# A change to a kernel

A Trainium2 kernel in raw Bass. Each change is traced through the code before it is run; then its result is given, and at the end why.

## The inputs

From the reference program:

~~~python
D_MODEL = 1024
BATCH = 1
SEQ = 256
DEPTH = 2
HEAD_DIM = 64
N_MIXERS = 4
GROUP_HEADS = D_MODEL // HEAD_DIM // N_MIXERS
GROUP_WIDTH = GROUP_HEADS * HEAD_DIM
MIX_WIDTH = N_MIXERS * GROUP_WIDTH
MLA_Q_RANK = 256
MLA_KV_RANK = 128
MLA_NOPE = 64
MLA_ROPE = 32
MLA_V = HEAD_DIM
DIL_CONFIGS = ((128, 1), (512, 4), (2048, 16))
DIFF_QK = HEAD_DIM // 2
DIFF_V = HEAD_DIM
D_FF_DENSE = 2816
N_EXPERTS = 8
TOP_K = 2
D_FF_EXPERT = 3584
N_DENSE = (DEPTH + 1) // 2
N_MOE = DEPTH // 2
ROPE_THETA = 10000.0
NORM_EPS = 1e-6
BLOCK = 128
NEG_INF = -1e30
IN_SIZES = (MLA_Q_RANK, MLA_KV_RANK, MLA_ROPE,
            GROUP_WIDTH, GROUP_WIDTH, GROUP_WIDTH,
            GROUP_WIDTH, GROUP_WIDTH, GROUP_WIDTH, GROUP_HEADS,
            GROUP_WIDTH, GROUP_WIDTH, GROUP_WIDTH)
IN_WIDTH = 2724
kernel_name = 'hybrid_parallel_group_decoder'
_drawn_inputs = setup_inputs
def setup_inputs(seed: int = 0) -> dict:
    key = jax.random.key(seed)
    ks = jax.random.split(key, 24)
    gain = lambda k, shape: 1.0 + _normal(k, shape, 0.01)
    return {
        'x': _normal(ks[0], (BATCH, SEQ, D_MODEL), 1.0),
        'g_mix': gain(ks[1], (DEPTH, D_MODEL)),
        'w_in': _normal(ks[2], (DEPTH, D_MODEL, IN_WIDTH), D_MODEL ** -0.5),
        'b_forget': _normal(ks[3], (DEPTH, GROUP_HEADS), 0.1),
        'g_q_lat': gain(ks[4], (DEPTH, MLA_Q_RANK)),
        'g_kv_lat': gain(ks[5], (DEPTH, MLA_KV_RANK)),
        'w_uq': _normal(ks[6], (DEPTH, MLA_Q_RANK, GROUP_HEADS * (MLA_NOPE + MLA_ROPE)), MLA_Q_RANK ** -0.5),
        'w_ukv': _normal(ks[7], (DEPTH, MLA_KV_RANK, GROUP_HEADS * (MLA_NOPE + MLA_V)), MLA_KV_RANK ** -0.5),
        'lambda_q1': _normal(ks[8], (DEPTH, DIFF_QK), 0.1),
        'lambda_k1': _normal(ks[9], (DEPTH, DIFF_QK), 0.1),
        'lambda_q2': _normal(ks[10], (DEPTH, DIFF_QK), 0.1),
        'lambda_k2': _normal(ks[11], (DEPTH, DIFF_QK), 0.1),
        'g_diff_sub': gain(ks[12], (DEPTH, DIFF_V)),
        'w_out': _normal(ks[13], (DEPTH, MIX_WIDTH, D_MODEL), MIX_WIDTH ** -0.5),
        'g_ffn': gain(ks[14], (DEPTH, D_MODEL)),
        'w_ffn_gate': _normal(ks[15], (N_DENSE, D_MODEL, D_FF_DENSE), D_MODEL ** -0.5),
        'w_ffn_up': _normal(ks[16], (N_DENSE, D_MODEL, D_FF_DENSE), D_MODEL ** -0.5),
        'w_ffn_down': _normal(ks[17], (N_DENSE, D_FF_DENSE, D_MODEL), D_FF_DENSE ** -0.5),
        'w_router': _normal(ks[18], (N_MOE, D_MODEL, N_EXPERTS), D_MODEL ** -0.5),
        'w_exp_gate': _normal(ks[19], (N_MOE, N_EXPERTS, D_MODEL, D_FF_EXPERT), D_MODEL ** -0.5),
        'w_exp_up': _normal(ks[20], (N_MOE, N_EXPERTS, D_MODEL, D_FF_EXPERT), D_MODEL ** -0.5),
        'w_exp_down': _normal(ks[21], (N_MOE, N_EXPERTS, D_FF_EXPERT, D_MODEL), D_FF_EXPERT ** -0.5),
        'g_final': gain(ks[22], (D_MODEL,)),
    }
def setup_inputs(seed=0):
    import zlib
    import numpy as np
    out = dict(_drawn_inputs(seed))
    spreads = {}
    factors = {'g_mix': 3.965,
     'g_q_lat': 8.0,
     'g_kv_lat': 8.0,
     'g_diff_sub': 16.034,
     'g_final': 31.929,
     'g_ffn': 5.279}
    for name, (base, spread) in spreads.items():
        noise = np.random.default_rng([zlib.crc32(name.encode()), seed]).standard_normal(out[name].shape)
        drawn = base * np.exp(spread * noise) if base else spread * noise
        out[name] = jnp.asarray(drawn.astype(out[name].dtype))
    for name, factor in factors.items():
        out[name] = (out[name] * factor).astype(out[name].dtype)
    return out
~~~

## The kernel

This version passes the check below. Parts that the changes do not touch are left out, as marked.

~~~python
import math
from contextlib import ExitStack
import concourse.bass as bass
import numpy as np
from concourse import mybir
F32 = mybir.dt.float32
F32R = mybir.dt.float32r
I32 = mybir.dt.int32
U32 = mybir.dt.uint32
ALU = mybir.AluOpType
ACT = mybir.ActivationFunctionType
AX = mybir.AxisListType
P = 128
D_MODEL, SEQ, DEPTH = 1024, 256, 2
TILES = SEQ // P
KC = D_MODEL // P
HEADS, HEAD_DIM = 4, 64
# ... lines 18 to 22 left out
D_FF, D_FF_EXPERT, EXPERTS = 2816, 3584, 8
# ... lines 24 to 28 left out
QB, KB_, VB = 416, 672, 928
QCOL, KCOL, VCOL, FCOL = 1184, 1440, 1696, 1952
QD, KD, VD = 1956, 2212, 2468
Z_COLS = ((0, 416), (QD, VD), (VD, IN_WIDTH), (QB, VB), (VB, KCOL), (KCOL, FCOL))
NZ = len(Z_COLS)
RING = 7
SLOT = 4096
FW = 512
FF_STEPS = -(-D_FF // FW)
EX_STEPS = D_FF_EXPERT // FW
EX_CHUNKS = 3 * EX_STEPS
assert EX_CHUNKS % RING == 0
SLOTS = 128
ROUNDS = -(-SEQ // SLOTS)
ITEMS = EXPERTS * ROUNDS
JOBS = (("D", 0, 8, 0, 128), ("D", 1, 4, 0, 256), ("D", 1, 4, 4, 256), ("A", 0, 4, 0, 128),
        ("A", 1, 4, 0, 256), ("B", 0, 4, 0, 128), ("B", 1, 4, 0, 256), ("C", 0, 4, 0, 128),
        ("C", 1, 4, 0, 256))
NJ = len(JOBS)
# ... lines 48 to 63 stand in the diff
         "Y0": (15, 16), "YB": (17,), "YC": (18, 19)}
# ... lines 65 to 71 left out
    g, _, n, _, _ = JOBS[k]
# ... lines 73 to 76 left out
    g, _, n, _, nk = JOBS[k]
# ... lines 78 to 83 left out
CONST = {}
# ... lines 85 to 88 left out
    parts = [
        ("ident", np.eye(P)),
        ("causal", np.where(d1 >= 0, 0.0, NEG)),
        ("dilated", np.where(count > 0, np.log(np.maximum(count, 1)), NEG)),
        ("tri", (p <= np.arange(P)[None, :]).astype(float)),
        ("ones", np.ones((P, P))),
# ... lines 95 to 100 left out
    for half in (16, 32):
# ... lines 102 to 106 left out
    at = 0
    for name, a in parts:
        CONST[name] = (at, a.shape[1])
        at += a.shape[1]
    return np.ascontiguousarray(np.concatenate([a for _, a in parts], axis=1).astype(np.float32))
CONSTANTS = _constants()
ALL = slice(None)
def plan_chunks(w):
    chunks = []
# ... lines 116 to 144 left out
        at = order.index(("u", j))
        for what, n in (("silu", at), ("act", at + 1), ("parts", at + 2)):
# ... lines 147 to 158 left out
FF_UNITS = 3 * D_FF // P
FF_BASE = MIX_UNITS
# ... lines 161 to 163 left out
FF_AT = L_CHUNKS
# ... lines 165 to 167 left out
SPLIT_DOWN = 2
# ... lines 169 to 174 stand in the diff
def mixer_unit(l, j):
# ... lines 176 to 178 left out
FF_UNIT = {c: FF_BASE + sum(ff_quarters(s) for _, s in ff_order(FF_STEPS)[:i]) for i, c in enumerate(ff_order(FF_STEPS))}
# ... lines 180 to 188 left out
def chunk_slot(n):
    return SLOT_OF[n] if n < EX_AT else EX_SLOTS[(n - EX_AT) % RING]
def units_through(n):
    if FF_AT <= n < L1_AT:
        kind, s = ff_order(FF_STEPS)[n - FF_AT]
# ... lines 194 to 198 left out
def build(nc, w, out):
    chunks = plan_chunks(w)
# ... lines 201 to 206 stand in the diff
    for c in range(EX_CHUNKS):
# ... lines 208 to 210 left out
    with ExitStack() as ctx:
        def sb(name, shape, dt=F32):
            return ctx.enter_context(nc.sbuf_tensor(name, shape, dt))
        def sem(name):
            return ctx.enter_context(nc.semaphore(name))
        ps = ctx.enter_context(nc.psum_tensor("ps", [P, 8, 512], F32))
        mixer_mem = ExitStack()
        def mx(name, shape, dt=F32):
            return mixer_mem.enter_context(nc.sbuf_tensor(name, shape, dt))
        ring_a = sb("ring_a", [P, RING_A, SLOT])
        split = sb("split", [P, UNITS, 2, 1024], F32R)
        hTs = sb("hTs", [P, 2, KC, SEQ], F32R)
        x = sb("x", [P, TILES, D_MODEL])
        hn = sb("hn", [P, TILES, D_MODEL])
        y = hn
        hT = sb("hT", [P, KC, SEQ])
        yTs = hTs
        const = sb("const", [P, CONSTANTS.shape[1]])
# ... lines 229 to 235 left out
        neg_lam = sb("neg_lam", [P, DEPTH])
        w_r = sb("w_r", [P, KC, EXPERTS])
        g_row = sb("g_row", [P, D_MODEL])
        sumsq = sb("sumsq", [P, 6, TILES])
        rstd = sb("rstd", [P, 6, TILES])
        half_neg = sb("half_neg", [P, 8])
        empty_i = sb("empty_i", [P, 3 * EXPERTS], U32)
        meta = sb("meta", [P, ROUNDS, EXPERTS, 3], U32)
        neg_max = sb("neg_max", [P, NJ, 8])
        row_sum = sb("row_sum", [P, NJ, 8])
        row_inv = sb("row_inv", [P, NJ, 8])
# ... lines 247 to 268 left out
        E = mx("E", [P, 2, 1024])
# ... lines 270 to 275 left out
        acts = sb("acts", [P, 2, 4 * SEQ], F32R)
# ... lines 277 to 294 left out
        slots_d = nc.dram_tensor("slot_rows", (ROUNDS * SLOTS * EXPERTS, 3), U32).ap()
        def cst(name):
            a, n = CONST[name]
            return const[:, a:a + n]
# ... lines 299 to 304 stand in the diff
        slot_in = [sem(f"slot_in{i}") for i in range(RING)]
        sq_done = sem("sq_done")
        rstd_done = sem("rstd_done")
        hn_done = sem("hn_done")
        hT_ps = sem("hT_ps")
        hT_done = sem("hT_done")
        x_done = sem("x_done")
# ... lines 312 to 337 left out
        comb_done = per_layer("comb_done")
# ... lines 339 to 346 left out
        hi_done = sem("hi_done")
        lo_done = sem("lo_done")
        unit_done = sem("unit_done")
        hTh_done = sem("hTh_done")
        hTl_done = sem("hTl_done")
# ... lines 352 to 355 left out
        ff_ps = sem("ff_ps")
        logit_ps, top_done, route_exp, chosen_done = sem("logit_ps"), sem("top_done"), sem("route_exp"), sem("chosen_done")
        rank_ps, count_ps, count_done = sem("rank_ps"), sem("count_ps"), sem("count_done")
        grow_in = sem("grow_in")
        empty_done, empty_out = sem("empty_done"), sem("empty_out")
# ... lines 361 to 382 left out
        def gains(n):
            a = GAIN_AT["g_ffn" if n % 2 else "g_mix"] + (n // 2) * KC
            return g_cols[:, a:a + KC]
        def bc(ap, axis, shape):
            return ap.unsqueeze(axis).to_broadcast(shape)
# ... lines 388 to 399 left out
        def slot_view(n, first, shape):
            a, b = shape
            return slot_buf(n)[:, first:first + a * b].rearrange("p (a b) -> p a b", a=a)
# ... lines 403 to 406 left out
        def ex_unit(u, cols=1024):
            return split[:, u % UNITS, 0, 0:cols], split[:, u % UNITS, 1, 0:cols]
# ... lines 409 to 419 left out
        def xcols(h):
            return slice(h * 512, (h + 1) * 512)
# ... lines 422 to 429 left out
        def _(sp):
            def slot_free(n):
# ... lines 432 to 436 left out
                if before:
# ... lines 438 to 440 left out
                    else:
                        sp.wait_ge(lo_done, units_through(m))
            def load(n):
                slot_free(n)
                for first, shape, cols, src in chunks[n]:
                    sp.dma_start(slot_view(n, first, shape)[:, :, cols], src).then_inc(slot_in[chunk_slot(n)], 16)
# ... lines 447 to 453 stand in the diff
            for l in range(DEPTH):
# ... lines 455 to 459 left out
            assert 16 * len(first) == FIRST_IN
# ... lines 461 to 467 stand in the diff
            for i, name in enumerate(("lambda_q1", "lambda_k1", "lambda_q2", "lambda_k2")):
# ... lines 469 to 479 left out
            def expert_chunk(i, e, c):
                n = EX_AT + c
                if c < RING:
                    slot_free(n)
                sp.wait_ge(lo_done, i * EX_UNITS + (EX_BASE + 4 * (c - RING + 1)))
                kind, s = ff_order(EX_STEPS)[c % EX_CHUNKS]
                if kind == "d":
                    dst = slot_view(n, 0, (4, D_MODEL))
                    src = down_w[:, bass.ds(e * FQ + 4 * s, 4), :]
                else:
                    dst = slot_view(n, 0, (KC, FW))
                    src = (gate_w if kind == "g" else up_w)[:, bass.ds(e * KC, KC), s * FW:(s + 1) * FW]
                sp.dma_start(dst, src).then_inc(slot_in[chunk_slot(n)], 16)
# ... lines 493 to 517 left out
        def _(pool):
            links = [0]
            def link(ins):
                links[0] += 1
                ins.then_inc(pool_c, 1)
                pool.wait_ge(pool_c, links[0])
# ... lines 524 to 530 left out
            def rope_b_tile(l, t):
# ... lines 532 to 539 left out
                pool.tensor_tensor(v, a, b, ALU.add).then_inc(rope_b[l], 1)
            def mixer(l):
                norm(2 * l)
                pool.wait_ge(lat_sq[l], 1)
                link(pool.tensor_scalar(lat_r[:, :, 0], lat_ss[:, :, 0], 1.0 / Q_RANK, EPS, ALU.mult, ALU.add))
# ... lines 545 to 550 stand in the diff
# ... lines 551 to 559 left out
            def token_rows():
                for t in range(TILES):
                    pool.wait_ge(hn_done, TILES + t + 1)
                    pool.dma_start(hn_d[t * P:(t + 1) * P, :], hn[:, t, :]).then_inc(hn_out, 16)
                pool.dma_start(g_row[:, :], w["g_final"].partition_broadcast(P)).then_inc(grow_in, 16)
# ... lines 565 to 590 left out
            def second_round(r):
# ... lines 592 to 602 left out
# ... lines 603 to 616 stand in the diff
# ... lines 617 to 629 left out
        def _(act):
            links = [0]
            def link(ins):
                links[0] += 1
                ins.then_inc(act_c, 1)
                act.wait_ge(act_c, links[0])
            def squares(n, t):
                act.activation(hn[:, t, :], x[:, t, :], ACT.Square, accum_out=sumsq[:, n, t:t + 1]).then_inc(sq_done, 1)
            def norm_in(l):
                n = 2 * l
                if l:
                    mixer_high(l, "Z00")
                high_hT(n, 0)
                high_hT(n, 1)
                if l == 0:
                    mixer_high(l, "Z00")
                high_hT(n, 2)
                high_hT(n, 3)
                for t in range(TILES):
                    if n == 0:
                        act.wait_ge(x_in[t], 16)
                    else:
                        act.wait_ge(x_done, 2 * (n - 1) + t + 1)
                    squares(n, t)
            def norm(n):
# ... lines 655 to 680 stand in the diff
            def mixer(l):
# ... lines 682 to 713 left out
                def y_high(step):
                    for t, b in enumerate(BATCH[step]):
# ... lines 716 to 723 left out
                        if step == "Y0":
                            act.activation(yTs[:, 0, 6:8, tok], src[:, 0:2], ACT.Copy, scale=g_sub[:, l:l + 1])
                            act.activation(yTs[:, 0, 0:2, tok], src[:, 2:4], ACT.Copy).then_inc(yh_done[l], 1)
                        else:
# ... lines 728 to 746 stand in the diff
# ... lines 747 to 767 left out
            def dense_chunk(kind, s, first=0, last=4):
                n = FF_POS[(kind, s)]
                if first == 0:
                    act.wait_ge(slot_in[chunk_slot(n)], landed[n])
                for v, src in ff_parts(kind, s)[first:last]:
                    if v >= UNITS:
                        act.wait_ge(unit_done, v + 1 - UNITS)
                    dst = ex_unit(v, src.shape[1] * src.shape[2])[0]
                    act.activation(as_block(dst, src.shape[1]), src, ACT.Copy).then_inc(hi_done, 1)
            def expert_chunk(i, c, first=0, last=4):
                if first == 0:
                    act.wait_ge(slot_in[chunk_slot(EX_AT + c)],
                                i * EX_LAND + (landed_ex[c % EX_CHUNKS] + (c // EX_CHUNKS) * EX_LAND))
                for u in range(first, last):
# ... lines 782 to 796 stand in the diff
                        dense_chunk(kind, s)
                    for what, j in after.get(n, ()):
                        nq = ff_quarters(j)
                        if what == "silu":
                            act.wait_ge(unit_done, FF_UNIT[("g", j)] + nq)
# ... lines 802 to 886 left out
        def _(dve):
            links = [0]
            def link(ins):
# ... lines 890 to 912 stand in the diff
                    _, _, wid, src = mixer_part(l, j)
                    high, lo = ex_unit(v, 2 * wid)
                    dve.wait_ge(hi_done, v + 1)
                    low(as_block(lo, 2), src, as_block(high, 2), lo_done)
# ... lines 917 to 927 left out
            def mixer(l):
# ... lines 929 to 978 left out
                def combine(k):
                    _, _, n, _, nk = JOBS[k]
# ... lines 981 to 991 stand in the diff
                    c0 = YCOL[g] + (s0 // 2) * HEAD_DIM
                    o = ps[:, 6, 0:nh * HEAD_DIM]
                    dst = y[:, t, c0:c0 + nh * HEAD_DIM]
                    if g != "D":
                        dve.wait_ge(exp_done[l], k + 1)
# ... lines 997 to 1003 stand in the diff
                                                bc(row_inv[:, k, 0:4].rearrange("p (a b) -> p a b", a=2), 3,
# ... lines 1005 to 1021 left out
                def y_low(step):
                    for t, b in enumerate(BATCH[step]):
# ... lines 1024 to 1034 left out
                        else:
# ... lines 1036 to 1061 stand in the diff
                    elif step == "LT":
# ... lines 1063 to 1092 left out
                    elif step == "CS":
                        src = batch(BATCH["CS"][0])[:, 0:TILES * HEADS].rearrange("p (t h) -> p t h", t=TILES)
                        dve.tensor_copy(qC[:, :, :, HEAD_DIM], src)
                        dve.tensor_scalar(kC[:, :, :, HEAD_DIM + 1], src, -1.0, None, ALU.mult).then_inc(bt_done[l], 1)
                    elif step[0] == "J":
# ... lines 1098 to 1110 stand in the diff
                for t in range(TILES):
# ... lines 1112 to 1118 left out
            def low(dst, src, high, signal):
                dve.tensor_tensor(dst, src, high.bitcast(F32), ALU.subtract).then_inc(signal, 1)
            def dense_chunk(kind, s, first=0, last=4):
                for v, src in ff_parts(kind, s)[first:last]:
                    n = src.shape[1]
                    high, lo = ex_unit(v, n * src.shape[2])
                    dve.wait_ge(hi_done, v + 1)
                    low(as_block(lo, n), src, as_block(high, n), lo_done)
            def expert_chunk(i, c, first=0, last=4):
                for u in range(first, last):
                    v = EX_BASE + 4 * c + u
                    high, lo = ex_unit(v)
# ... lines 1131 to 1143 stand in the diff
                    if n:
                        dense_chunk(kind, s)
                    for what, j in after.get(n, ()):
                        nq = ff_quarters(j)
                        if what == "act":
                            dve.wait_ge(ff_sd, j + 1)
                            dve.wait_ge(unit_done, FF_UNIT[("u", j)] + nq)
                            dve.tensor_tensor(ff_act[:, 0:nq * SEQ].rearrange("p (b n) -> p b n", n=512),
                                              ff_act[:, 0:nq * SEQ].rearrange("p (b n) -> p b n", n=512),
                                              ps[:, 2:2 + nq // 2, :], ALU.mult).then_inc(ff_ad, 1)
# ... lines 1154 to 1173 stand in the diff
                link(dve.tensor_scalar(logits[:, t, :], ps[:, t, 0:EXPERTS], rstd[:, 3, t:t + 1], None,
# ... lines 1175 to 1187 left out
            def slot_facts():
# ... lines 1189 to 1204 left out
                dve.tensor_tensor(gates[:, 1, :], route[:, 1, :], gates[:, 0, :], ALU.mult).then_inc(slots_done, 1)
            def count_tokens():
                dve.wait_ge(count_ps, 1)
# ... lines 1208 to 1217 stand in the diff
                slot_facts()
                count_tokens()
            def back_rows():
                dve.wait_ge(meta_in, 16 * ROUNDS)
# ... lines 1222 to 1263 left out
            def add_last():
# ... lines 1265 to 1267 left out
                for t in range(TILES):
                    dve.wait_ge(x_back[t], 16)
                    for h in range(2):
                        dve.wait_ge(back_ps, 2 * t + h + 1)
# ... lines 1272 to 1278 stand in the diff
                                             ALU.mult, ALU.mult).then_inc(out_ready, 1)
# ... lines 1280 to 1286 left out
            def lambdas():
                dve.wait_ge(lam_exp, 1)
                link(dve.tensor_tensor(neg_lam[:, :], lam_s[:, 1, :], lam_s[:, 0, :], ALU.subtract))
                for l in range(DEPTH):
                    link(dve.tensor_scalar(neg_lam[:, l:l + 1], neg_lam[:, l:l + 1],
                                           -(0.8 - 0.6 * math.exp(-0.3 * l)), None, ALU.add))
# ... lines 1293 to 1299 stand in the diff
                ins = dve.tensor_scalar(g_sub[:, l:l + 1], g_cols[:, a:a + 1], 1.0 - (0.8 - 0.6 * math.exp(-0.3 * l)), None,
                                        ALU.mult)
# ... lines 1302 to 1310 stand in the diff
            add_last()
# ... lines 1312 to 1320 left out
        @block.tensor
# ... lines 1322 to 1336 stand in the diff
                                           (hn if n == 1 else x)[:, t, k * P:(k + 1) * P], ident)
                    ins.then_inc(hT_ps, 1)
            def arrived(n):
                pe.wait_ge(slot_in[chunk_slot(n)], landed[n])
            def three(dst, a, b, first, last):
                for i, (ia, ib) in enumerate(((0, 0), (0, 1), (1, 0))):
                    ins = pe.matmul(dst, a[ia], b[ib], start=(first and i == 0), stop=(last and i == 2))
                return ins
            def mixer(l):
# ... lines 1346 to 1354 left out
                def z_unit(j):
                    c, u = divmod(j, 4)
                    ks, wid, parts = mixer_parts(j)
                    if j == 4 * 3:
                        pe.wait_ge(ukv_done[l], TILES)
# ... lines 1360 to 1366 stand in the diff
                            ins = three(ps[:, t, 0:wid], [hTs[:, p, k, t * P:(t + 1) * P] for p in range(2)],
# ... lines 1368 to 1455 left out
                for step in MIXER:
# ... lines 1457 to 1498 left out
                    elif step in ("QA", "QC"):
                        for i, b in enumerate(BATCH[step]):
# ... lines 1501 to 1513 left out
                                ins = pe.transpose(bank[0:rows, h * P:(h + 1) * P], src[:, h, :], ident)
# ... lines 1515 to 1520 stand in the diff
                        pe.matmul(bank[:, HEADS:2 * HEADS], tri, fg[:, 5, 1, :], start=False,
# ... lines 1522 to 1545 left out
                    elif step[0] == "J":
# ... lines 1547 to 1556 left out
                        if 1 <= k <= NJ and pt_batches(k - 1) == 2:
# ... lines 1558 to 1563 stand in the diff
                        pe.wait_ge(ff_al, s + 1)
                    elif kind == "g" and s:
# ... lines 1566 to 1584 stand in the diff
# ... lines 1585 to 1587 left out
                        ins.then_inc(unit_done, 1)
# ... lines 1589 to 1595 stand in the diff
# ... lines 1596 to 1639 left out
            def down(i, j, quarters):
                n = i * EX_STEPS + j
                pe.wait_ge(actl_done, n + 1)
                if n == 0:
                    pe.wait_ge(count_done, 1)
                elif j == 0:
                    pe.wait_ge(eo_done, 2 * i)
                for q in quarters:
                    parts = unit(i, EX_POS[("d", j)], q)
                    for h in range(2):
                        ins = three(ps[:, 2 + h, :], [ex_actTs[n % 2][:, p, q, :] for p in range(2)],
                                    [p[:, xcols(h)] for p in parts],
                                    j == 0 and q == 0, j == EX_STEPS - 1 and q == 3)
                    ins.then_inc(unit_done, 1)
# ... lines 1654 to 1718 left out
~~~

## The check

Each version is built for the chip and then run in the instruction-level simulator with its race detector on. The run must end, and the outputs must be finite and agree with the reference within bounds. A version can fail by a data race, a semaphore race, a deadlock, NaN or inf, wrong values, a read of memory that it has not written, or a refusal by the build. The simulator fills memory that was never written with NaN and refuses most reads of bytes that still belong to an earlier tile.

## Change 1, to the kernel above

~~~diff
--- before.py
+++ after.py
@@ -48,16 +48,22 @@
 SCALE = {"A": QK_A ** -0.5, "B": HEAD_DIM ** -0.5, "C": 1.0, "D": DIFF_QK ** -0.5}
 YCOL = {"A": 0, "B": GROUP, "C": 2 * GROUP, "D": 3 * GROUP}
 D_JOBS = 3
-MIXER = ["Z00", "Z01", "Z10", "Z11", "LT", "Z20", "LM", "QD", "J0", "Z21", "Z30", "J1", "F1", "Z31", "J2",
-         "F2", "Z40", "QA", "J3", "Z41", "J4", "QB", "Z50", "CS", "J5", "Z51", "J6", "QC", "Y0", "J7",
-         "W0", "J8", "W1", "YB", "J9", "W2", "J10", "W3", "YC", "W4"]
+MIXER = ["Z00", "Z01", "Z10", "Z11", "LT", "Z20", "LM", "Z21", "QD", "F1", "J0", "Z30", "Z31", "J1", "F2",
+         "Z40", "J2", "QA", "Z41", "J3", "Z50", "J4", "QB", "CS", "Z51", "J5", "QC", "J6", "Y0", "W0", "J7",
+         "W1", "J8", "W2", "YB", "J9", "W3", "J10", "W4", "YC", "W5"]
 Z_STEPS = [s for s in MIXER if s[0] in "ZW"]
 W_UNITS = [(0, (6, 7)), (0, (0, 1)), (1, (6, 7)), (1, (0, 1)), (0, (2, 3)), (1, (2, 3)), (0, (4, 5)), (1, (4, 5))]
 STEP_UNITS = {}
 for _s in Z_STEPS:
-    _n = 1 if _s in ("W2", "W3") else 2
+    _n = 1 if _s in ("W0", "W1", "W3", "W4") else 2
     _a = sum(len(u) for u in STEP_UNITS.values())
     STEP_UNITS[_s] = range(_a, _a + _n)
+HIGH_AT = {"Z00": ["Z01"], "Z01": ["Z10"], "Z10": ["Z11"], "Z11": ["Z20"], "Z20": ["Z21"], "Z21": ["Z30"],
+           "QD": ["Z31"], "Z31": ["Z40"], "Z40": ["Z41"], "Z41": ["Z50"], "Z50": ["Z51"], "Z51": ["W0", "W1"],
+           "QC": ["W2"], "W2": ["W3", "W4"], "W3": ["W5"]}
+LOW_AT = {"Z00": ["Z01"], "Z01": ["Z10"], "Z10": ["Z11"], "Z11": ["Z20"], "Z20": ["Z21"], "Z21": ["Z30"],
+          "J0": ["Z31"], "J1": ["Z40"], "J2": ["Z41"], "J3": ["Z50"], "Z50": ["Z51"], "Z51": ["W0", "W1"],
+          "W0": ["W2"], "W2": ["W3", "W4"], "W3": ["W5"]}
 MIX_UNITS = 4 * NZ + len(W_UNITS)
 assert sum(len(u) for u in STEP_UNITS.values()) == MIX_UNITS
 BATCH = {"LT": (0, 1), "QD": (2, 3), "QA": (4, 5, 6, 7), "QB": (8, 9), "CS": (10,), "QC": (11, 12, 13, 14),
@@ -169,6 +175,9 @@
 LAST_ITEM = EXPERTS - 1
 EX_POS = {c: i for i, c in enumerate(ff_order(EX_STEPS))}
 FF_POS = {c: FF_AT + i for i, c in enumerate(ff_order(FF_STEPS))}
+HT_BASE = {0: 0, 2: 4, 3: 8}
+def tile_half(n, b):
+    return divmod(b, 2) if n % 2 else (b % 2, b // 2)
 MIXER_CHUNKS = ["Z0", "Z1", "LM", "Z2", "Z3", "Z4", "Z5", "W0", "W1"]
 def mixer_chunk(l, name):
     return (L1_AT if l else 0) + MIXER_CHUNKS.index(name)
@@ -201,6 +210,9 @@
     assert len(chunks) == EX_AT
     landed, fill = [], [0] * RING
     for n, loads in enumerate(chunks):
+        if n == 0:
+            landed.append(0)
+            continue
         fill[chunk_slot(n)] += 16 * len(loads)
         landed.append(fill[chunk_slot(n)])
     landed_ex = []
@@ -299,6 +311,8 @@
         ident, tri, ones = cst("ident"), cst("tri"), cst("ones")
         x_in = [sem(f"x_in{t}") for t in range(TILES)]
         first_in = sem("first_in")
+        const_in = sem("const_in")
+        z0_in = [sem(f"z0_in{u}") for u in range(4)]
         small_in = sem("small_in")
         g_ps, g_done = sem("g_ps"), sem("g_done")
         gfin_in = sem("gfin_in")
@@ -447,7 +461,8 @@
             def load_x(t):
                 sp.dma_start(x[:, t, :], w["x"][0].rearrange("(t p) d -> p t d", p=P)[:, t, :]).then_inc(x_in[t], 16)
             load_x(0)
-            first = [(const[:, :], w["const"])]
+            head = CONST["ident"][1]
+            first = [(const[:, 0:head], w["const"][:, 0:head])]
             for name in ("g_mix", "g_ffn"):
                 a = GAIN_AT[name]
                 first.append((g_rows[a:a + DEPTH * KC, :], w[name].rearrange("l (c p) -> (l c) p", p=P)))
@@ -461,7 +476,10 @@
             for dst, src in first:
                 sp.dma_start(dst, src).then_inc(first_in, 16)
             load_x(1)
-            load(0)
+            (_, shape, _, src), = chunks[0]
+            for u in range(4):
+                sp.dma_start(slot_view(0, 0, shape)[:, 2 * u:2 * u + 2, :], src[:, 2 * u:2 * u + 2, :]).then_inc(z0_in[u], 16)
+            sp.dma_start(const[:, head:], w["const"][:, head:]).then_inc(const_in, 16)
             small = [(w_r[:, :, :], w["w_router"][0].rearrange("(c p) e -> p c e", p=P)),
                      (b_f[:, :, :].rearrange("p l h -> p (l h)"),
                       w["b_forget"].rearrange("l h -> (l h)").partition_broadcast(P))]
@@ -545,6 +563,7 @@
                 link(pool.tensor_scalar(lat_r[:, :, 1], lat_ss[:, :, 1], 1.0 / KV_RANK, EPS, ALU.mult, ALU.add))
                 flat = lat_r[:, :, :].rearrange("p a b -> p (a b)")
                 pool.tensor_tensor(flat, flat, half_neg[:, 0:4], ALU.pow).then_inc(lat_rs[l], 1)
+                pool.wait_ge(const_in, 16)
                 for t in range(TILES):
                     pool.wait_ge(z_done[l], 2 * 3 + t + 1)
                     if t:
@@ -603,14 +622,17 @@
                 reload()
                 norm(2 * DEPTH + r)
             link(pool.memset(half_neg[:, :], -0.5))
-            pool.dma_start(g_row[:, :], w["g_ffn"][DEPTH - 1].partition_broadcast(P)).then_inc(grow_in, 16)
-            pool.wait_ge(empty_done, 1)
-            for r in range(ROUNDS):
-                pool.dma_start(slots_d.rearrange("(r p e) k -> r p (e k)", r=ROUNDS, p=P)[r],
-                               empty_i[:, :]).then_inc(empty_out, 16)
+            pool.dma_start(g_row[:, :], w["g_ffn"][0].partition_broadcast(P)).then_inc(grow_in, 16)
             for l in range(DEPTH):
                 mixer(l)
                 norm(2 * l + 1)
+                if l == 0:
+                    pool.wait_ge(hn_done, TILES)
+                    pool.dma_start(g_row[:, :], w["g_ffn"][1].partition_broadcast(P)).then_inc(grow_in, 16)
+                    pool.wait_ge(empty_done, 1)
+                    for r in range(ROUNDS):
+                        pool.dma_start(slots_d.rearrange("(r p e) k -> r p (e k)", r=ROUNDS, p=P)[r],
+                                       empty_i[:, :]).then_inc(empty_out, 16)
             token_rows()
             slot_table()
             pool.wait_ge(hn_out, 16 * TILES)
@@ -655,26 +677,24 @@
                 for t in range(TILES):
                     act.wait_ge(x_done, 2 * (n - 1) + t + 1)
                     squares(n, t)
-                    if n == 1 and t:
-                        high_hT(n, 0)
-                        high_hT(n, 1)
-                    elif n == 3:
+                    if n == 3:
                         act.dma_start(xy_d[t * P:(t + 1) * P, :], x[:, t, :]).then_inc(xy_out, 16)
-                        expert_chunk(0, 0, t, t + 1)
-                    else:
-                        dense_chunk("g", 0, 0, 2)
-                    if n == 1:
-                        act.wait_ge(rstd_done, TILES * n + t + 1)
-                        act.activation(hn[:, t, :], x[:, t, :], ACT.Copy,
-                                       scale=rstd[:, n, t:t + 1]).then_inc(hn_done, 1)
-                if n == 3:
+                if n == 1:
+                    for b in range(4):
+                        act.wait_ge(hT_ps, 4 * n + b + 1)
+                        high(n, b, ps[:, 2 + b % 2, :].rearrange("p (c n) -> p c n", c=4))
+                    dense_chunk("g", 0, 2, 4)
+                else:
                     act.dma_start(xy_d[SEQ:SEQ + P, :], x[:, 0, :]).then_inc(xy_out, 16)
                     expert_chunk(0, 0, 2, 4)
             def mixer_high(l, step):
                 for j in STEP_UNITS[step]:
                     v = mixer_unit(l, j)
                     n, _, wid, src = mixer_part(l, j)
-                    act.wait_ge(slot_in[chunk_slot(n)], landed[n])
+                    if n == 0:
+                        act.wait_ge(z0_in[j], 16)
+                    else:
+                        act.wait_ge(slot_in[chunk_slot(n)], landed[n])
                     if v >= UNITS:
                         act.wait_ge(unit_done, v + 1 - UNITS)
                     act.activation(as_block(ex_unit(v, 2 * wid)[0], 2), src, ACT.Copy).then_inc(hi_done, 1)
@@ -728,19 +748,16 @@
                             act.activation(yTs[:, 0, 4:6, tok], src, ACT.Copy).then_inc(yh_done[l], 1)
                 norm_in(l)
                 for step in MIXER:
-                    if step[0] in "ZW" and step != Z_STEPS[-1]:
-                        after = Z_STEPS[Z_STEPS.index(step) + 1]
-                        if step == "W1":
-                            mixer_high(l, "W2")
-                            mixer_high(l, "W3")
-                        elif step == "W2":
-                            mixer_high(l, "W4")
-                        elif step != "W3":
-                            mixer_high(l, after)
+                    for what in HIGH_AT.get(step, ()):
+                        mixer_high(l, what)
+                    if step == Z_STEPS[-1] and l == 0:
+                        dense_chunk("g", 0, 0, 2)
+                    elif step == Z_STEPS[-1]:
+                        expert_chunk(0, 0, 0, 2)
                     if step[0] == "Z" and step[2] == "1":
                         for t in range(TILES):
                             z_chunk(int(step[1]), t)
-                    if step == "Z01" and l == 0:
+                    if step == "Z10" and l == 0:
                         act.wait_ge(lam_sum, 1)
                         act.activation(lam_s[:, :, :], lam_s[:, :, :], ACT.Exp).then_inc(lam_exp, 1)
                     elif step in Y_COLS:
@@ -782,15 +799,14 @@
                     v = EX_BASE + 4 * c + u
                     act.wait_ge(unit_done, i * EX_UNITS + (v + 1 - UNITS))
                     act.activation(ex_unit(v)[0], ex_part(c, u), ACT.Copy).then_inc(hi_done, 1)
+            def high(n, b, src):
+                t, half = tile_half(n, b)
+                act.activation(hTs[:, 0, 4 * half:4 * half + 4, t * P:(t + 1) * P], src, ACT.Copy).then_inc(hTh_done, 1)
             def high_hT(n, b):
-                t, half = divmod(b, 2)
-                act.wait_ge(hT_done, 4 * n + b + 1)
-                at = (slice(4 * half, 4 * half + 4), slice(t * P, (t + 1) * P))
-                act.activation(hTs[:, 0, at[0], at[1]], hT[:, at[0], at[1]], ACT.Copy).then_inc(hTh_done, 1)
+                t, half = tile_half(n, b)
+                act.wait_ge(hT_done, HT_BASE[n] + b + 1)
+                high(n, b, hT[:, 4 * half:4 * half + 4, t * P:(t + 1) * P])
             def dense_ff():
-                high_hT(1, 2)
-                high_hT(1, 3)
-                dense_chunk("g", 0, 2, 4)
                 after = tasks(FF_STEPS)
                 for n, (kind, s) in enumerate(ff_order(FF_STEPS)):
                     if n:
@@ -890,23 +906,38 @@
                 links[0] += 1
                 ins.then_inc(dve_c, 1)
                 dve.wait_ge(dve_c, links[0])
-            def norm_T(n):
+            def turned(n, b):
+                t, half = tile_half(n, b)
+                dve.wait_ge(hT_ps, 4 * n + b + 1)
+                g = bc(gains(n)[:, 4 * half:4 * half + 4], 2, [P, 4, P])
+                dve.tensor_tensor(hT[:, 4 * half:4 * half + 4, t * P:(t + 1) * P],
+                                  ps[:, 2 + b % 2, :].rearrange("p (c n) -> p c n", c=4), g,
+                                  ALU.mult).then_inc(hT_done, 1)
+            def norm_in(n):
+                for first in (0, 2):
+                    for b in (first, first + 1):
+                        turned(n, b)
+                    if n == 0 and first == 0:
+                        mixer_low(0, "Z00")
+                    for b in (first, first + 1):
+                        low_hT(n, b)
+            def token_rows(n, t):
+                dve.wait_ge(grow_in, 16 if n == 1 else 32)
+                dve.wait_ge(rstd_done, TILES * n + t + 1)
+                dve.scalar_tensor_tensor(hn[:, t, :], x[:, t, :], rstd[:, n, t:t + 1], g_row[:, :],
+                                         ALU.mult, ALU.mult).then_inc(hn_done, 1)
+            def norm_ff():
+                token_rows(1, 0)
+                token_rows(1, 1)
                 for b in range(4):
-                    t, half = divmod(b, 2)
-                    if b == 2 and n == 1:
-                        dense_chunk("g", 0, 0, 2)
-                        low_hT(n, 0)
-                        low_hT(n, 1)
-                    elif b == 2 and n == 3:
-                        expert_chunk(0, 0, 0, 1)
-                    elif b == 2:
-                        low_hT(n, 0)
-                        low_hT(n, 1)
-                    dve.wait_ge(hT_ps, 4 * n + b + 1)
-                    g = bc(gains(n)[:, 4 * half:4 * half + 4], 2, [P, 4, P])
-                    dve.tensor_tensor(hT[:, 4 * half:4 * half + 4, t * P:(t + 1) * P],
-                                      ps[:, 2 + b % 2, :].rearrange("p (c n) -> p c n", c=4), g,
-                                      ALU.mult).then_inc(hT_done, 1)
+                    t, half = tile_half(1, b)
+                    dve.wait_ge(hTh_done, 4 + b + 1)
+                    at = (slice(4 * half, 4 * half + 4), slice(t * P, (t + 1) * P))
+                    low(hTs[:, 1, at[0], at[1]], ps[:, 2 + b % 2, :].rearrange("p (c n) -> p c n", c=4),
+                        hTs[:, 0, at[0], at[1]], hTl_done)
+            def norm_route():
+                for b in range(4):
+                    turned(3, b)
             def mixer_low(l, step):
                 for j in STEP_UNITS[step]:
                     v = mixer_unit(l, j)
@@ -981,11 +1012,15 @@
                     dve.wait_ge(exp_done[l], k + 1)
                     link(dve.reciprocal(row_inv[:, k, 0:n], row_sum[:, k, 0:n]))
                     r = row_inv[:, k, 0:n].rearrange("p (m i r) -> p m i r", m=2, i=2)
-                    link(dve.tensor_scalar(r[:, :, 1], r[:, :, 1], neg_lam[:, l:l + 1], None, ALU.mult))
-                    e = E[:, k % 2, 0:n * nk].rearrange("p (s n) -> p s n", s=n)
-                    link(dve.tensor_tensor(e, e, bc(row_inv[:, k, 0:n], 2, [P, n, nk]), ALU.mult))
-                    e = E[:, k % 2, 0:n * nk].rearrange("p (m i r) -> p m i r", m=2, i=2)
-                    dve.tensor_tensor(e[:, :, 0, :], e[:, :, 0, :], e[:, :, 1, :], ALU.add).then_inc(comb_done[l], 1)
+                    sums = row_sum[:, k, 0:n].rearrange("p (m i r) -> p m i r", m=2, i=2)
+                    link(dve.scalar_tensor_tensor(r[:, :, 1], r[:, :, 1], neg_lam[:, l:l + 1], sums[:, :, 0],
+                                                  ALU.mult, ALU.mult))
+                    e = E[:, k % 2, 0:n * nk].rearrange("p (m i r n) -> p m i r n", m=2, i=2, n=nk)
+                    for m in range(2):
+                        for j in range(n // 4):
+                            ins = dve.scalar_tensor_tensor(e[:, m, 0, j, :], e[:, m, 1, j, :], r[:, m, 1, j:j + 1],
+                                                           e[:, m, 0, j, :], ALU.mult, ALU.add)
+                    ins.then_inc(comb_done[l], 1)
                 def output(k):
                     g, t, n, s0, _ = JOBS[k]
                     nh = n // 2 if g == "D" else n
@@ -997,7 +1032,10 @@
                         link(dve.reciprocal(row_inv[:, k, 0:n], row_sum[:, k, 0:n]))
                     dve.wait_ge(pv_ps[l], k + 1)
                     if g == "D":
-                        ins = dve.tensor_copy(dst, o)
+                        r = row_inv[:, k, 0:n].rearrange("p (m i r) -> p m i r", m=2, i=2)[:, :, 0, :]
+                        ins = dve.tensor_tensor(dst.rearrange("p (r m d) -> p r m d", m=2, d=HEAD_DIM),
+                                                o.rearrange("p (r m d) -> p r m d", m=2, d=HEAD_DIM),
+                                                bc(r.rearrange("p m r -> p r m"), 3, [P, n // 4, 2, HEAD_DIM]), ALU.mult)
                     elif g == "B":
                         ins = dve.tensor_tensor(dst.rearrange("p (b a d) -> p a b d", a=2, b=2),
                                                 o.rearrange("p (b a d) -> p a b d", a=2, b=2),
@@ -1036,26 +1074,21 @@
                             low(yTs[:, 1, 4:6, tok], src, yTs[:, 0, 4:6, tok], bt_done[l])
                 yd = y[:, :, 3 * GROUP:].rearrange("p t (h d) -> p t h d", h=HEADS)
                 ropes = [0]
-                if l:
-                    mixer_low(l, "Z00")
-                norm_T(2 * l)
-                if l == 0:
-                    mixer_low(l, "Z00")
-                low_hT(2 * l, 2)
-                low_hT(2 * l, 3)
+                norm_in(2 * l)
                 for step in MIXER:
-                    if step[0] in "ZW" and step != Z_STEPS[-1]:
-                        after = Z_STEPS[Z_STEPS.index(step) + 1]
-                        if step == "W1":
-                            mixer_low(l, "W2")
-                            mixer_low(l, "W3")
-                        elif step == "W2":
-                            mixer_low(l, "W4")
-                        elif step != "W3":
-                            mixer_low(l, after)
-                    if step == "Z00" and l == 0:
+                    if step[0] != "J":
+                        for what in LOW_AT.get(step, ()):
+                            mixer_low(l, what)
+                    if step == Z_STEPS[-1] and l == 0:
+                        dense_chunk("g", 0, 0, 2)
+                    elif step == Z_STEPS[-1]:
+                        expert_chunk(0, 0, 0, 2)
+                    if step == "Z01" and l == 0:
                         lambda_sums()
                     elif step == "Z10":
+                        if l == 0:
+                            dve.wait_ge(const_in, 16)
+                            dve.tensor_copy(empty_i[:, :], cst("empty")).then_inc(empty_done, 1)
                         latents()
                     elif step == "Z11" and l == 0:
                         lambdas()
@@ -1098,13 +1131,15 @@
                         k = int(step[1:])
                         if 1 <= k <= D_JOBS:
                             combine(k - 1)
+                        for what in LOW_AT.get(step, ()):
+                            mixer_low(l, what)
                         if k < NJ:
                             mask(k)
                         if k >= 2:
                             output(k - 2)
                         if k - 2 == D_JOBS - 1:
                             squares_d()
-                    elif step == "Z50":
+                    elif step == "Z51":
                         norm_d()
                     elif step in Y_COLS:
                         y_low(step)
@@ -1131,13 +1166,11 @@
                     dve.wait_ge(hi_done, i * EX_UNITS + (v + 1))
                     low(lo, ex_part(c, u), high, lo_done)
             def low_hT(n, b):
-                t, half = divmod(b, 2)
+                t, half = tile_half(n, b)
                 dve.wait_ge(hTh_done, 4 * n + b + 1)
                 at = (slice(4 * half, 4 * half + 4), slice(t * P, (t + 1) * P))
                 low(hTs[:, 1, at[0], at[1]], hT[:, at[0], at[1]], hTs[:, 0, at[0], at[1]], hTl_done)
             def dense_ff():
-                low_hT(1, 2)
-                low_hT(1, 3)
                 dense_chunk("g", 0, 2, 4)
                 after = tasks(FF_STEPS)
                 for n, (kind, s) in enumerate(ff_order(FF_STEPS)):
@@ -1154,20 +1187,16 @@
                         elif what == "parts":
                             dve.wait_ge(ff_ah, j + 1)
                             low(acts[:, 1, 0:nq * SEQ], ff_act[:, 0:nq * SEQ], acts[:, 0, 0:nq * SEQ], ff_al)
+                mixer_low(1, "Z00")
                 dve.wait_ge(x_done, 2)
                 for t in range(TILES):
-                    if t == 0:
-                        dve.wait_ge(ff_ps, 1)
-                    else:
-                        dve.wait_ge(unit_done, FF_BASE + FF_UNITS)
-                    dve.tensor_tensor(x[:, t, :], x[:, t, :],
-                                      ps[:, 4 + 2 * t:6 + 2 * t, :].rearrange("p a b -> p (a b)"),
-                                      ALU.add).then_inc(x_done, 1)
-            def token_rows(t):
-                dve.wait_ge(grow_in, 16)
-                dve.wait_ge(rstd_done, TILES * 3 + t + 1)
-                dve.scalar_tensor_tensor(hn[:, t, :], x[:, t, :], rstd[:, 3, t:t + 1], g_row[:, :],
-                                         ALU.mult, ALU.mult).then_inc(hn_done, 1)
+                    for h in range(2):
+                        if (t, h) == (TILES - 1, 1):
+                            dve.wait_ge(unit_done, FF_BASE + FF_UNITS)
+                        else:
+                            dve.wait_ge(ff_ps, 2 * t + h + 1)
+                        ins = dve.tensor_tensor(x[:, t, xcols(h)], x[:, t, xcols(h)], ps[:, 4 + 2 * t + h, :], ALU.add)
+                    ins.then_inc(x_done, 1)
             def route_tile(t):
                 dve.wait_ge(logit_ps, t + 1)
                 dve.wait_ge(rstd_done, TILES * 3 + t + 1)
@@ -1208,10 +1237,10 @@
                 link(dve.tensor_reduce(most[:, :], ps[:, 2, 0:EXPERTS], AX.X, ALU.max))
                 dve.tensor_copy(most_i[:, :], most[:, :]).then_inc(count_done, 1)
             def router():
-                token_rows(0)
+                token_rows(3, 0)
                 for t in range(TILES):
                     route_tile(t)
-                token_rows(1)
+                token_rows(3, 1)
                 for t in range(TILES):
                     place_tile(t)
                 expert_chunk(0, 0, 1, 4)
@@ -1272,7 +1301,7 @@
                         ins = dve.tensor_tensor(x[:, t, xcols(h)], x[:, t, xcols(h)], ps[:, 4 * t + h, :], ALU.add)
                     ins.then_inc(x_done, 1)
             def final_rows(n):
-                dve.wait_ge(grow_in, 32)
+                dve.wait_ge(grow_in, 48)
                 for t in range(TILES):
                     dve.wait_ge(rstd_done, TILES * n + t + 1)
                     dve.scalar_tensor_tensor(hn[:, t, :], x[:, t, :], rstd[:, n, t:t + 1], g_row[:, :],
@@ -1293,7 +1322,6 @@
             dve.wait_ge(first_in, FIRST_IN)
             dve.wait_ge(g_ps, 1)
             dve.tensor_copy(g_cols[:, :], ps[:, 7, 0:GAIN_ROWS]).then_inc(g_done, 1)
-            dve.tensor_copy(empty_i[:, :], cst("empty")).then_inc(empty_done, 1)
             dve.wait_ge(g_done, 1)
             for l in range(DEPTH):
                 a = GAIN_AT["g_diff_sub"] + l
@@ -1302,9 +1330,10 @@
             ins.then_inc(g_done, 1)
             for l in range(DEPTH):
                 mixer(l)
-                norm_T(2 * l + 1)
                 if l == 0:
+                    norm_ff()
                     dense_ff()
+            norm_route()
             router()
             token_low(0)
             expert_items(0)
@@ -1322,15 +1351,17 @@
         def _(pe):
             def norm_T(n):
                 for b in range(4):
-                    t, half = divmod(b, 2)
+                    t, half = tile_half(n, b)
                     if n == 1:
                         pe.wait_ge(hn_done, t + 1)
                     elif n:
                         pe.wait_ge(x_done, 2 * (n - 1) + t + 1)
                     else:
                         pe.wait_ge(x_in[t], 16)
-                    if b >= 2:
-                        pe.wait_ge(hT_done, 4 * n + b - 1)
+                    if b >= 2 and n == 1:
+                        pe.wait_ge(hTl_done, 4 + b - 1)
+                    elif b >= 2:
+                        pe.wait_ge(hT_done, HT_BASE[n] + b - 1)
                     for c in range(4):
                         k = 4 * half + c
                         ins = pe.transpose(ps[:, 2 + b % 2, c * P:(c + 1) * P],
@@ -1360,7 +1391,9 @@
                         pe.wait_ge(uq_done[l], TILES)
                     for t in range(TILES):
                         if j == 0:
-                            pe.wait_ge(hTl_done, 4 * 2 * l + 2 * t + 2)
+                            pe.wait_ge(hTl_done, 4 * 2 * l + t + 1)
+                        elif j == 2:
+                            pe.wait_ge(hTl_done, 4 * 2 * l + t + 3)
                         elif u == 0:
                             pe.wait_ge(z_done[l], 2 * (c - 1) + t + 1)
                         for i, k in enumerate(ks):
@@ -1515,6 +1548,7 @@
                             ins.then_inc(bt_ps[l], 1)
                     elif step == "CS":
                         pe.wait_ge(lf_done[l], 1)
+                        pe.wait_ge(const_in, 16)
                         bank = batch(BATCH["CS"][0])
                         pe.matmul(bank[:, 0:HEADS], tri, fg[:, 5, 0, :], start=True, stop=True)
                         pe.matmul(bank[:, HEADS:2 * HEADS], ones, fg[:, 5, 0, :], start=True, stop=False)
@@ -1558,6 +1592,24 @@
                             transposed(k - 1, 1)
             def dense_ff():
                 pe.wait_ge(hTl_done, 8)
+                def down(q, t, h, parts, first, last):
+                    a = q * SEQ + t * P
+                    return three(ps[:, 4 + 2 * t + h, :], [acts[:, i, a:a + P] for i in range(2)],
+                                 [p[:, xcols(h)] for p in parts], first, last)
+                def last_down(nq):
+                    units = []
+                    for q in range(nq):
+                        v = FF_UNIT[("d", FF_STEPS - 1)] + q
+                        pe.wait_ge(lo_done, v + 1)
+                        units.append(ex_unit(v))
+                    for t in range(TILES):
+                        for h in range(2):
+                            for q, parts in enumerate(units):
+                                ins = down(q, t, h, parts, False, q == nq - 1)
+                                if (t, h) == (TILES - 1, 1):
+                                    ins.then_inc(unit_done, 1)
+                            if (t, h) != (TILES - 1, 1):
+                                ins.then_inc(ff_ps, 1)
                 for kind, s in ff_order(FF_STEPS):
                     nq = ff_quarters(s)
                     if kind == "d":
@@ -1566,19 +1618,17 @@
                         pe.wait_ge(ff_sd, s)
                     elif s:
                         pe.wait_ge(ff_ad, s)
+                    if (kind, s) == ("d", FF_STEPS - 1):
+                        last_down(nq)
+                        continue
                     for q in range(nq):
                         v = FF_UNIT[(kind, s)] + q
                         pe.wait_ge(lo_done, v + 1)
                         parts = ex_unit(v)
                         if kind == "d":
-                            last = s == FF_STEPS - 1 and q == nq - 1
                             for t in range(TILES):
-                                a = q * SEQ + t * P
                                 for h in range(2):
-                                    ins = three(ps[:, 4 + 2 * t + h, :], [acts[:, i, a:a + P] for i in range(2)],
-                                                [p[:, xcols(h)] for p in parts], s == 0 and q == 0, last)
-                                if last and t == 0:
-                                    ins.then_inc(ff_ps, 1)
+                                    ins = down(q, t, h, parts, s == 0 and q == 0, False)
                         else:
                             first = 0 if kind == "g" else 2
                             dst = ps[:, first + q // 2, (q % 2) * SEQ:(q % 2 + 1) * SEQ]
@@ -1589,7 +1639,7 @@
             def router():
                 pe.wait_ge(small_in, SMALL_IN)
                 for t in range(TILES):
-                    pe.wait_ge(hT_done, 4 * 3 + 2 * t + 2)
+                    pe.wait_ge(hT_done, HT_BASE[3] + 2 * t + 2)
                     for k in range(KC):
                         ins = pe.matmul(ps[:, t, 0:EXPERTS], hT[:, k, t * P:(t + 1) * P], w_r[:, k, :],
                                         start=(k == 0), stop=(k == KC - 1))
~~~

### Trace

1. The hunks, in order.
- `MIXER`, `STEP_UNITS`, `HIGH_AT`, `LOW_AT`: step order and the prefetch of weight units into `split`, on `hi_done` and `lo_done`.
- `HT_BASE`, `tile_half`: index maps for `hT`, `hTs` and `hT_done`.
- `landed`: chunk 0 no longer counts on `slot_in`.
- `const_in`, `z0_in`; the const load is split at column 128; chunk 0 is loaded in four pieces.
- Pool: a `const_in` wait; `g_row` is loaded from `g_ffn[0]`, then `g_ffn[1]`; the empty-slot DMAs move.
- ACT `norm`, `mixer_high`, step loop, `high`/`high_hT`, `dense_ff`.
- DVE `turned`, `norm_in`, `token_rows`, `norm_ff`, `norm_route`, `combine`, `output`, step loop, `low_hT`, `dense_ff`, `router`, `final_rows`, `empty_i`.
- PE `norm_T`, `z_unit`, the CS wait, `last_down`, the router wait.

2. Units. The W steps have 1,1,2,1,1,2 units, eight in all, which equals `len(W_UNITS)`. The ACT order from `HIGH_AT` along `MIXER` is Z01, Z10, Z11, Z20, Z21, Z30, Z31 (at QD), Z40, Z41, Z50, Z51, W0, W1, W2 (at QC), W3, W4, W5. DVE visits the same sequence, with Z31 to Z50 inside J0 to J3. Is any low placed after its PE step? Z31's low is at J0, Z40's at J1, Z41's at J2, Z50's at J3 and W2's at W0; each precedes its PE step. The placement closes. The `unit_done` waits depend on `UNITS`, whose line is left out.

3. Chunk 0. `landed.append(0); continue` leaves `fill` alone, and `mixer_high` waits `z0_in[j]` for j = 0..3, where pieces 2u:2u+2 are meant to match the units. DVE's low follows through `hi_done`. The columns slice of chunk 0 is left out. No fault is printed here.

4. Const. Columns 0:128 come under `first_in`. DVE waits `const_in` at Z10 before `cst("empty")` and before the masks; Pool waits before its rope loop; PE waits before `tri` in CS. `empty_i` is written before `empty_done`, and Pool's DMAs wait for it. The printed readers close.

5. hT for n = 0. `tile_half(0,b)` gives (t0,h0), (t1,h0), (t0,h1), (t1,h1). Unit 0 waits `hTl_done` t+1 and unit 2 waits t+3. Unit 1 needs the same half as unit 0. PE's bank 2 at b=2 waits `hT_done` 1. For n = 2, `HT_BASE` 4 counts only n = 0, because n = 1 no longer increments `hT_done`; for n = 3 it is 8. This closes.

6. Norm n = 1. ACT's squares write `hn`; `rstd_done` follows; DVE rewrites `hn` with x·rstd·g under `grow_in` 16. PE transposes at b=2 after `hTl_done` 5 = 4+1, when both ACT's and DVE's reads of bank 2 are over, since low waits `hTh_done`. The reload of `g_row` waits `hn_done` 2, after both reads. `token_rows(3,…)` waits 32 and the final rows wait 48. The counts close.

7. `combine` and `output`. With e1, e2 and sums s1, s2, the code forms r1 = neg_lam·s1/s2, then e1 + r1·e2, then multiplies the product by 1/s1 in `output`. This equals e1/s1 + neg_lam·e2/s2, the old value. `link` orders the scalar write before its use as a pointer scalar. The slices e[:, m, 0, j] are disjoint, so no link is needed between them, and the last one signals. Row index [m,i,r] matches the output's (r m d). This closes.

8. Last dense down. `last_down` waits for the lows of both final units, sweeps four banks, and signals `ff_ps` 1, 2, 3 and then `unit_done` twice in (1,1). DVE adds bank by bank behind those. `mixer_low(1,"Z00")` before the adds waits on ACT's high, which does not need x. No cycle appears.

9. First dense and expert chunks. In layer 0, ACT does parts 0:2 at W5 and 2:4 in `norm`; DVE does 0:2 at W5 and `dense_chunk("g", 0, 2, 4)` in `dense_ff`. That is each part once. In layer 1, ACT does `expert_chunk(0, 0, 0, 2)` at W5 and `expert_chunk(0, 0, 2, 4)` in `norm`: units 0, 1, 2, 3. DVE does `expert_chunk(0, 0, 0, 2)` at W5: units 0, 1. Formerly `norm_T(3)` did only unit 0 (`expert_chunk(0, 0, 0, 1)`), and `router` kept `expert_chunk(0, 0, 1, 4)`. Is that second call adjusted? It stands unchanged as a context line in `router`. DVE therefore lowers units 0, 1, then 1, 2, 3: five increments for four units.

10. What the extra increment does, with B = `EX_BASE`. After W5 `lo_done` is B+2. In `router`, unit 1 again gives B+3, unit 2 gives B+4 and unit 3 gives B+5. Does the repeat of unit 1 alone clash with PE? PE's gate matmuls need the gathered tokens, whose `token_low(0)` comes after `router` on DVE, so that rewrite is harmless and writes the same values.

11. SP is not shielded. `expert_chunk` for c = RING = 7 waits `lo_done` ≥ B + 4·(7−7+1) = B+4, then loads into `chunk_slot(EX_AT + 7)`, which is `EX_SLOTS[0]`, chunk 0's slot. The value B+4 used to mean that unit 3 had been read. Now unit 2's low reaches it, while unit 3's `low(lo, ex_part(c, u), high, lo_done)` still has to read that slot. The `hi_done` wait covers ACT's read only through DVE's unit 3, so ACT's read is not covered by SP's wait either. Nothing printed orders this DMA write after that DVE read. Every later reload has the same gap of one unit.

12. PE meets the same shift. Unit 4 is needed at `lo_done` ≥ B+5, by the `v + 1` convention of the units. DVE reaches B+5 with unit 3. PE may read `split` for unit 4 while ACT's high and DVE's low writes of it are unordered. The expert PE `unit` body is left out, but the low side in SP is printed and already suffices. The offset persists, since `i * EX_UNITS + …` counts absolutely and no printed clear removes the surplus.

13. Could this be a hang or a semaphore race instead? A surplus only lets waits through early, and all `lo_done` increments come from DVE's ordered stream, so no wait is starved or met by rival increments. Wrong values may follow, but the unordered accesses come first. The forecast is a data race: the reload of the expert ring slot against DVE's low of the last quarter, and PE's read of a split unit against its writers, both from unit 1 being lowered twice.

Verdict before the run: it fails with a data race (chance of passing: 4 in 100).

### Result

The version failed with a data race.

~~~text
RaceCondition: Single-core race (core 0)
WRITE(ring_a) without proper synchronization with prior op READ(ring_a) which is DVE instruction #472, but this WRITE is only synchronized with DVE instructions through #471. The current op is SDMA packets on HWDGE queue of SP (qSPDynamicHW) engines 0,1,2,3,4,5,6,7,8,9,10,11,12,13,14,15 (#68 on engine 0).
Prior Instruction I-6261 : DVE TensorTensor wait:S[hi_done]>=134 out=[dt.float32r@split_set+3072:[[8192, 128], [1, 1024]]] in=[dt.float32@ring_a_set+11264:[[16384, 128], [1, 1024]], dt.float32@split_set+2048:[[8192, 128], [1, 1024]]] op=AluOpType.subtract  update:S[lo_done]++1
Current Instruction I-217 :  SP DMACopy out=[dt.float32@ring_a_set+8192:[[16384, 128], [1024, 4], [1, 1024]], R64[SP_bcreg0_lo:SP_bcreg0_hi]] in=[dt.float32@in_w_exp_down_set:R[SP_tmp_215][[1024, 128], [131072, 4], [1, 1024]], R64[SP_bcreg0_lo:SP_bcreg0_hi]] queue=qSPDynamicHW mode=Copy oob_is_err=True cce_op=AluOpType.bypass single_packet=False ant_dge_precooked=True  update:S[slot_in2]+=16
~~~

## Trying a fix

Steps 9 to 11 found it. `hi_done` 134 is the wait of unit 133; `ring_a_set+11264` is quarter 3 at `ring_a_set+8192`, which SP overwrites, synchronized only through DVE #471. The second unit 1 low in `router` must go, making its range 2 to 4.

~~~diff
--- before.py
+++ after.py
@@ -1244,5 +1244,5 @@
                 for t in range(TILES):
                     place_tile(t)
-                expert_chunk(0, 0, 1, 4)
+                expert_chunk(0, 0, 2, 4)
                 slot_facts()
                 count_tokens()
~~~

DVE now lowers units 0 and 1 at W5 and 2 and 3 in `router`, so `lo_done` rises four times for chunk 0, as SP and PE count it. ACT's ranges already match, and its highs for 2 and 3 do not wait on the removed low. No count or buffer is added. The risk is a later fault that the first race hid, in the expert or final part, where the printed counts of `hn_done` and `grow_in` agree. Chance of passing: 90 in 100.

The patched version passed the check.

The passing run confirms that one low per unit, units 2 and 3 in `router` after 0 and 1 at W5, is enough for the check; the patched version was not run on a chip. The patch cures the fault, and gives up no part of the change. Starting W5's DVE call at unit 0 only, with `router` left at `expert_chunk(0, 0, 1, 4)`, is another place to mend, though it would undo part of the move.

## Why change 1 failed

The rule is that a DMA write into a slot has to be ordered behind the last read of that slot, and an absolute count on `lo_done` gives that order only if the count cannot be reached before the increment that follows that read. SP's printed wait before the reload counts one increment for each unit. Before the change, `norm_T(3)` lowered unit 0 and `router` units 1 to 3, so the count stood for all four reads.

A chip is exposed too: the Trainium skill's overview says engines synchronize only through semaphores and calls unsynchronized access to the same memory a real hazard. Here DVE could read down weights in place of the chunk's last quarter. No run here shows whether a chip would lose that race.

The trace in hindsight. The forecast was right. Steps 9 to 11 decided it, and they hold against the message and the passing run.

Step 12, PE taking unit 4 at B+5, was not reported by the run, and the expert `unit` body is left out. The surplus increment behind it is gone in the patched version. Steps 2 (`UNITS`), 3 (chunk 0's columns) and 10 (the token gather) lean on left-out lines. The passing run, which differs by one line, settles the open doubts of steps 2 to 8 for the check only.

To carry over. When a change moves part of a counted sequence of units to an earlier place, check on each engine that the old call's range shrinks to match. One repeated unit lets every later absolute wait on that semaphore pass one unit early.
